# A change to a kernel

A Trainium2 kernel in raw Bass. Each change is traced through the code before it is run; then its result is given, and at the end why.

## The inputs

From the reference program:

~~~python
D_MODEL = 2048
BATCH = 1
SEQ = 256
DEPTH = 2
CHUNK = 64
EPS = 1e-6
M_HEADS = 8
M_DV = D_MODEL // 2 // M_HEADS
M_DK = M_DV // 2
M_CONV = 4
G_HEADS = 4
G_DV = D_MODEL // 2 // G_HEADS
G_DK = G_DV // 2
G_RANK = 16
G_TAU = 16.0
S5_GROUP = 16
S5_GROUPS = D_MODEL // S5_GROUP
S5_STATE = 64
D_FF = ((8 * D_MODEL) // 3 + 127) // 128 * 128
FFN_CONV = 3
M_QK = M_HEADS * M_DK
M_V = M_HEADS * M_DV
G_QK = G_HEADS * G_DK
G_V = G_HEADS * G_DV
SPLITS = (M_QK, M_QK, M_V, M_V, M_HEADS, M_HEADS, G_QK, G_QK, G_V, G_V, G_RANK)
SPLIT_IDX = tuple(np.cumsum(SPLITS)[:-1].tolist())
IN_WIDTH = sum(SPLITS)
MIX_WIDTH = M_V + G_V
N_EVEN = (DEPTH + 1) // 2
N_ODD = DEPTH // 2
kernel_name = "hybrid_mlstm_gla_s5_streaming_encoder"
~~~

The reference program's inputs, by name, type and shape:

~~~text
x: float32 [1, 256, 2048]
norm_mix: float32 [2, 2048]
norm_ffn: float32 [2, 2048]
ffn_w_up: float32 [2, 2048, 11008]
ffn_conv_w: float32 [2, 3, 11008]
ffn_conv_b: float32 [2, 11008]
ffn_w_down: float32 [2, 5504, 2048]
norm_final: float32 [2048]
w_in: float32 [1, 2048, 6176]
m_conv_w: float32 [1, 4, 1024]
m_conv_b: float32 [1, 1024]
m_b_igate: float32 [1, 8]
m_b_fgate: float32 [1, 8]
m_head_norm: float32 [1, 1024]
g_w_gate: float32 [1, 16, 512]
g_b_gate: float32 [1, 512]
g_head_norm: float32 [1, 1024]
w_out: float32 [1, 2048, 2048]
s5_lambda_re: float32 [1, 128, 64]
s5_lambda_im: float32 [1, 128, 64]
s5_log_dt: float32 [1, 128]
s5_b_re: float32 [1, 128, 64, 16]
s5_b_im: float32 [1, 128, 64, 16]
s5_c_re: float32 [1, 128, 16, 64]
s5_c_im: float32 [1, 128, 16, 64]
s5_d: float32 [1, 2048]
s5_w_glu: float32 [1, 2048, 2048]
s5_b_glu: float32 [1, 2048]
~~~

## The kernel

This version passes the check below. Parts that the changes do not touch are left out, as marked.

~~~python
import math
from contextlib import ExitStack, contextmanager
import concourse.bass as bass
from concourse import mybir
P = 128
D = 2048
L = 256
KT = D // P
FF = ((8 * D) // 3 + P - 1) // P * P
FT = FF // P
EPS = 1e-6
M_HEADS, M_DV, M_DK = 8, 128, 64
# ... lines 13 to 16 left out
S5_P, S5_N = 16, 64
S5_G = D // S5_P
PAIRS = S5_G // 2
T5 = 4
# ... lines 21 to 63 left out
        self.eng, self.sem, self.n, self.off = eng, sem, 0, 0
# ... lines 65 to 76 left out
def hybrid_encoder(nc, t, out):
    f32, f32r, i32, u32 = mybir.dt.float32, mybir.dt.float32r, mybir.dt.int32, mybir.dt.uint32
    ACT, ALU = mybir.ActivationFunctionType, mybir.AluOpType
    V, A, G, TE = nc.vector, nc.scalar, nc.gpsimd, nc.tensor
    MUL, ADD, SUB, MAX, MIN = ALU.mult, ALU.add, ALU.subtract, ALU.max, ALU.min
    ctx = ExitStack()
    with ctx:
        def sem(name):
            return ctx.enter_context(nc.semaphore(name))
        def sb(name, shape, dt=f32):
            return ctx.enter_context(nc.sbuf_tensor(name, shape, dt))
        s5_p = nc.dram_tensor("s5_p", [KT, P, 2 * 4 * S5_N], f32, kind="Internal").ap()
        s5_c = nc.dram_tensor("s5_c", [KT, P, 2 * 4 * T5 * S5_P], f32, kind="Internal").ap()
        s5_t = nc.dram_tensor("s5_t", [KT, P, T5 * S5_P * T5], f32, kind="Internal").ap()
        s5_rot = nc.dram_tensor("s5_rot", [KT, P, 2, 4 * C5], f32, kind="Internal").ap()
        u_dram = nc.dram_tensor("u_dram", [KT // 2, P, T5 * 2 * C5], f32, kind="Internal").ap()
        h = sb("h", [P, KT, L])
        raw = sb("raw", [P, RING, BW])
        hi = sb("hi", [P, RING, BW], f32r)
        lo = sb("lo", [P, RING, BW], f32r)
        gap_front = sb("gap_front", [P, 40])
        with ExitStack() as phase:
            def ph(name, shape, dt=f32):
                return phase.enter_context(nc.sbuf_tensor(name, shape, dt))
            bc_in = ph("bc_in", [P, 2, 2, 4, 2, S5_P])
# ... lines 102 to 108 stand in the diff
        xh, xl = xx[:, :, 0, :], xx[:, :, 1, :]
        gap_back = sb("gap_back", [P, 88])
        par = sb("par", [P, NCOLS])
        ident = sb("ident", [P, P])
        ones = sb("ones", [P, P])
        strip = sb("strip", [P, 2 * HEADS - 1])
        ssq = sb("ssq", [P, L])
        root_t, rstd_t = sb("root_t", [P, L // P]), sb("rstd_t", [P, L // P])
        sqt = sb("sqt", [P, L])
        rstd = sb("rstd", [P, L])
        sqt_root = sb("sqt_root", [P, L])
        ut = sb("ut", [P, 2, 4, L])
        th = sb("th", [P, 2, L])
        lowt = sb("lowt", [P, 2, L])
        sumt = sb("sumt", [P, 2, L])
        tab = sb("tab", [P, 3, 2 * L])
        cgv = sb("cgv", [P, 2, L])
# ... lines 126 to 131 left out
        steps = sb("steps", [P, T5, 2, S5_P, T5])
        skip = sb("skip", [P, KT, S5_P])
        hb_glu = sb("hb_glu", [P, KT])
        with ExitStack() as phase:
            gqk = ph("gqk", [P, 2 * G_HEADS, L])
            mqk = ph("mqk", [P, 8, L])
            vals = ph("vals", [P, 2, KT * P])
            gates = ph("gates", [P, KT, L])
            nt = ph("nt", [P, KT, L])
            decay = ph("decay", [P, G_HEADS, L])
            xk = ph("xk", [P, 2, G_HEADS, L])
            at = ph("at", [P, G_HEADS, 3, P])
            masks = ph("masks", [P, 7, P])
            a_t = ph("a_t", [P, 2, M_HEADS])
        with ExitStack() as phase:
            aa = ph("aa", [P, FT, 2, L], f32r)
            ah, al = aa[:, :, 0, :], aa[:, :, 1, :]
        with ExitStack() as phase:
            pad = ph("pad", [P, ROT_FREE, 2, L])
            rot_c = ph("rot_c", [P, PAIRS, C5])
            rot_s = ph("rot_s", [P, PAIRS, C5])
            rot_t = ph("rot_t", [P, 2, PAIRS * C5 // 2])
        with ExitStack() as phase:
            uu = ph("uu", [P, 4, 4, 4, C5])
            p_op = ph("p_op", [P, OP_SLOTS, 4 * 2, S5_N])
            rot = ph("rot", [P, ROT_SLOTS, 2, 4, C5])
            t_op = ph("t_op", [P, OP_SLOTS, 4, T5 * S5_P])
            c_op = ph("c_op", [P, OP_SLOTS, 2 * 4, T5 * S5_P])
            qq = ph("qq", [P, 2, 2, 4, C5])
            yg = ph("yg", [P, 4, 4, 4, C5])
        with ExitStack() as phase:
            fin_pad = ph("fin_pad", [P, XA, 2, L])
            fin = ph("fin", [P, KT, L])
# ... lines 165 to 167 left out
        pb = psum[2:8]
        def col(name, j=0, n=P):
            return par[0:n, COLS[name] + j:COLS[name] + j + 1]
        ones_l = ones[:, 0:1].broadcast_to([P, L])
# ... lines 172 to 183 left out
        rw = tab[:, 2, 0:L]
        x_sq = vals[:, :, :].rearrange("p a b -> p (a b)").rearrange("p (q k t) -> p q k t", q=4, k=4)
        wg = nt[0:G_RANK, 0:2, :].rearrange("p a b -> p (a b)")
        neg_m, exp_m = sqt[0:HEADS, :], ssq[0:M_HEADS, :]
        ych = uu
        xo = [ut[:, 1, :, :].rearrange("p a b -> p (a b)").rearrange("p (z m c) -> p z m c", z=4, m=4),
              tab[:, 1:3, :].rearrange("p a b -> p (a b)").rearrange("p (z m c) -> p z m c", z=4, m=4)]
        by_cos = (cgv[:, :, :].rearrange("p a (m c) -> p a m c", m=4),
                  tab[:, 0, :].rearrange("p (a m c) -> p a m c", a=2, m=4))
        by_sin = [acc[1 - o][:, :].rearrange("p (a m c) -> p a m c", a=2, m=4) for o in range(2)]
        rdat = lowt[:, :, :].rearrange("p s (m c) -> p s m c", m=4)
        states = pb[2:5]
        rr5 = rstd[:, 0:C5]
        def move_y(eng, x, m):
            k0, k1 = Y_PARTS[x]
            eng.dma_start(ych[2 * S5_P * m:2 * S5_P * (m + 1), k0 // 4, :, k0 % 4:k0 % 4 + k1 - k0, :]
# ... lines 200 to 205 stand in the diff
        z = lambda n: z5[:, n, :]
        lam = nt[:, 8, 0:3 * PAIRS].rearrange("p (a m) -> p a m", a=3)
        zv_all = nt[:, 9:16, :].rearrange("p a b -> p (a b)").rearrange("p (n v m) -> p n v m", v=2, m=PAIRS)
        zv = lambda n: zv_all[:, n - 6, :, :]
        MAGIC = 1.5 * 2.0 ** 23
        logits_new = sem("logits_new")
        params_in, gate_in, s5_in = sem("params_in"), sem("gate_in"), sem("s5_in")
        x_in = [sem(f"x_in{q}") for q in range(4)]
        sq_new, first_sum = sem("sq_new"), sem("first_sum")
        raw_full = [sem(f"raw_full{i}") for i in range(RING)]
        hi_done, lo_done, block_used = sem("hi_done"), sem("lo_done"), sem("block_used")
        tile_read = sem("tile_read")
        low_done, conv_new = sem("low_done"), sem("conv_new")
        gate_new, glu_new = sem("gate_new"), sem("glu_new")
        consts_ready, masks_ready = sem("consts_ready"), sem("masks_ready")
        act_chain, dve_chain, pool_chain = sem("act_chain"), sem("dve_chain"), sem("pool_chain")
        ssq_ready, norm_sum, norm_root = sem("ssq_ready"), sem("norm_sum"), sem("norm_root")
        last_square = sem("last_square")
        norm_diag, norm_wide = sem("norm_diag"), sem("norm_wide")
        xh_new, xl_new = sem("xh_new"), sem("xl_new")
        poly_new = sem("poly_new")
        gains_in, gl_new, qk_scaled, sum_scaled = sem("gains_in"), sem("gl_new"), sem("qk_scaled"), sem("sum_scaled")
        tanh_done = sem("tanh_done")
        qk_tap = sem("qk_tap")
        scaled_new, tap_new = sem("scaled_new"), sem("tap_new")
        a_new, ah_new, al_new = sem("a_new"), sem("ah_new"), sem("al_new")
# ... lines 232 to 242 stand in the diff
        rows_new, em_new, a_turned, a_t_new = sem("rows_new"), sem("em_new"), sem("a_turned"), sem("a_t_new")
        v_staged, v_copied = sem("v_staged"), sem("v_copied")
        gla_x, gla_e, gla_qk = sem("gla_x"), sem("gla_e"), sem("gla_qk")
        gla_mm, gla_copied = sem("gla_mm"), sem("gla_copied")
        nm_bc, xe_new, e_new, e_masked = sem("nm_bc"), sem("xe_new"), sem("e_new"), sem("e_masked")
        s_done, st_new, num_done, num_read = sem("s_done"), sem("st_new"), sem("num_done"), sem("num_read")
        rows_done, dd_new, root_rows = sem("rows_done"), sem("dd_new"), sem("root_rows")
        rr_new, rr_bc = sem("rr_new"), sem("rr_bc")
        mix_new, mixh_new, mixl_new = sem("mix_new"), sem("mixh_new"), sem("mixl_new")
        dd_square, gated_new = sem("dd_square"), sem("gated_new")
        us_new, u_out, uk_new = sem("us_new"), sem("u_out"), sem("uk_new")
        u_in = [sem(f"u_in{x}") for x in range(KT // 2)]
        p_full, c_full, t_full = ([sem(f"{x}_full{s}") for s in range(OP_SLOTS)] for x in ("p", "c", "t"))
        rot_full = [sem(f"rot_full{s}") for s in range(ROT_SLOTS)]
        x_zero = sem("x_zero")
        x_done, x_read, in_new = sem("x_done"), sem("x_read"), sem("in_new")
# ... lines 259 to 266 left out
        def act_split(a, b0, n, i, js):
            for j in js:
                s, first, per = place(b0, n, j)
                a.wait_ge(raw_full[s], 16 * first + 16 * per * i)
                if b0 + j >= RING or not isinstance(i, int):
                    a.wait_ge(block_used, b0 + j - RING + 1 + n * i)
                A.activation(hi[:, s, :], raw[:, s, :], ACT.Copy).then_inc(hi_done, 1)
# ... lines 274 to 279 left out
        def pe_tile(p, b0, n, i, j0, q, q_i, blocks, x2, ready, step=None):
            bank = acc[q % 2]
            if q >= 2 or not isinstance(q_i, int):
# ... lines 283 to 301 left out
        def low_half(a, q, used, **kw):
            a.wait_ge(block_used, used)
            A.activation(lowt[:, q % 2, :], acc[q % 2][:, L:], ACT.Copy, **kw).then_inc(low_done, 1)
# ... lines 305 to 338 left out
        def dve_diag(v, chain, n):
            v.wait_ge(norm_root, n)
            chain(V.reciprocal(rstd_t[:, :], root_t[:, :]))
            for x in range(L // P):
                last = V.tensor_scalar(rstd[:, x * P:(x + 1) * P], ident[:, :], rstd_t[:, x:x + 1], None, MUL)
# ... lines 344 to 351 left out
        def gain_high(a, layer, k, done, value):
            a.wait_ge(done, value)
            A.activation(xh_of(layer)[:, bass.ds(k, 1), :], h[:, bass.ds(k, 1), :], ACT.Copy,
                         scale=par[:, bass.ds(gain_cols[layer] + k, 1)]).then_inc(xh_new, 1)
        def gain_low(v, layer, k):
            v.wait_ge(xh_new, KT + layer * KT + k + 1)
            V.scalar_tensor_tensor(xl_of(layer)[:, bass.ds(k, 1), :], h[:, bass.ds(k, 1), :],
                                   par[:, bass.ds(gain_cols[layer] + k, 1)],
                                   xh_of(layer)[:, bass.ds(k, 1), :].bitcast(f32), MUL, SUB).then_inc(xl_new, 1)
        block = ctx.enter_context(nc.Block())
        @block.sync
        def _(sp):
            sp.dma_start(par[:, 0:KT], t["par"][:, 0:KT]).then_inc(gains_in, 16)
            def load_x(q):
                sp.dma_start(h[:, 4 * q:4 * q + 4, :], t["x"][:, 4 * q:4 * q + 4, :]).then_inc(x_in[q], 16)
            load_x(0)
            sp.dma_start(lam[:, :, :], t["lam"]).then_inc(s5_in, 16)
            def fetch(b0, n, i, j, src, width):
                s, _, _ = place(b0, n, j)
                if b0 + j >= RING or not isinstance(i, int):
                    sp.wait_ge(lo_done, b0 + j - RING + 1 + n * i)
                sp.dma_start(raw[:, s, 0:width], src).then_inc(raw_full[s], 16)
            def fetch_columns(name, b0, blocks, base=0):
# ... lines 375 to 377 left out
                with sp.Fori(1, blocks // 4) as i:
# ... lines 379 to 382 left out
            def fetch_down(name, b0, before=None, start=0):
                w = t[name]
                def pair(i):
                    for m in range(2):
                        first = isinstance(i, int) and i == 0 and m == 0
# ... lines 388 to 397 left out
                with sp.Fori(start, KT // 2) as i:
                    pair(i)
            def load_bc(i, s):
                kt = 2 * i + s
                if isinstance(i, int):
                    sp.wait_ge(x_free, 1)
                else:
                    sp.wait_ge(s5_kt_new, kt - 1)
                    sp.wait_ge(s5_pt_new, kt - 1)
                for part, name in enumerate(("s5_b", "s5_c")):
                    sp.dma_start(bc_in[:, s, part, :, :, :].rearrange("p m a n -> p (m a n)"),
                                 t[name][:, bass.ds(kt * 4 * 2 * S5_P, 4 * 2 * S5_P)]).then_inc(bc_full[s], 16)
# ... lines 410 to 416 left out
            sp.dma_start(par[:, KT:], t["par"][:, KT:]).then_inc(params_in, 16)
            sp.dma_start(wg, t["g_w_gate"]).then_inc(gate_in, 16)
# ... lines 419 to 423 left out
            for j in range(2):
                fetch(B_GLU, 4, 0, j, w[j, :, :], BW)
            def load_u(x):
                sp.wait_ge(u_out, 16 * (x + 1))
                sp.dma_start(uu[:, x // 2, :, x % 2 * 2:x % 2 * 2 + 2, :].rearrange("p m k c -> p m (k c)"),
                             u_dram[x, :, :].rearrange("(m x) (j n) -> (x j) m n", m=4, j=T5)).then_inc(u_in[x], 16)
            def load_p(kt):
                s = kt % OP_SLOTS
                sp.wait_ge(s5_dma_p, 32 * (kt + 1))
                if kt >= OP_SLOTS:
                    sp.wait_ge(x_done, kt - OP_SLOTS + 1)
                sp.dma_start(p_op[:, s, :, :].rearrange("p x n -> p (x n)"), s5_p[kt, :, :]).then_inc(p_full[s], 16)
            def load_rot(kt):
                s = kt % ROT_SLOTS
                if kt >= ROT_SLOTS:
                    sp.wait_ge(xo_new, kt - ROT_SLOTS + 1)
                sp.dma_start(rot[:, s, :, :, :].rearrange("p a m c -> p a (m c)"),
# ... lines 441 to 447 stand in the diff
                             ).then_inc(t_full[s], 16)
            def load_c(kt):
                s = kt % OP_SLOTS
                sp.wait_ge(s5_dma_c[kt % 2], 16 * (kt // 2 + 1))
                if kt >= OP_SLOTS:
                    sp.wait_ge(y_done, kt - OP_SLOTS + 1)
                sp.dma_start(c_op[:, s, :, :].rearrange("p x n -> p (x n)"), s5_c[kt, :, :]).then_inc(c_full[s], 16)
            def freed(groups):
                sp.wait_ge(block_used, B_GLU - len(DOWN_BLOCKS) + groups)
            freed(1)
            for x in range(KT // 2 - 1):
                load_u(x)
            freed(2)
            for kt in range(4):
                load_p(kt)
            freed(3)
            for kt in range(4):
# ... lines 465 to 492 left out
            sp.wait_ge(yg_pair, KT // 2)
            for m in range(2, 4):
                move_y(sp, len(Y_PARTS) - 1, m)
            sp.wait_ge(ys_in[len(Y_PARTS) - 1], 64)
            for j in range(2, 4):
                fetch(B_GLU, 4, 1, j, w[4 + j, :, :], BW)
            with sp.Fori(2, KT // 2) as i:
# ... lines 500 to 503 left out
            for q, (k0, k1) in enumerate(OUT_PARTS):
                sp.wait_ge(fin_new, q + 1)
                sp.dma_start(out[:, k0:k1, :], fin[:, k0:k1, :]).then_inc(out_sem, 16)
            sp.wait_ge(out_sem, 16 * len(OUT_PARTS))
        @block.gpsimd
        def _(g):
            chain = Chain(g, pool_chain)
            chain(G.memset(ident[:, :], 0.0))
            chain(G.affine_select(out=ident[:, :], in_=ident[:, :], compare_op=ALU.not_equal, fill=1.0,
# ... lines 513 to 525 left out
            for part in LN2:
                chain(G.tensor_scalar(z(12), z(1), -part, None, MUL))
# ... lines 528 to 547 left out
            chain(G.memset(rtmp[:, 0, 0:S5_P], 0.0))
            for x in range(P // S5_P):
                chain(G.tensor_tensor(rtmp[:, 0, 0:S5_P], rtmp[:, 0, 0:S5_P],
                                      ident[:, S5_P * x:S5_P * (x + 1)], ADD))
# ... lines 552 to 560 left out
            for part in TWO_PI:
                chain(G.tensor_scalar(z(12), z(1), -part, None, MUL))
# ... lines 563 to 585 left out
            def gla_exponents(m):
# ... lines 587 to 591 left out
                mid = b[:, :, 0, n - 1:n].broadcast_to([P, G_HEADS * L // (2 * n), n])
# ... lines 593 to 633 left out
            chain(G.tensor_tensor(skip[:, :, :], rtmp[:, 0, 0:S5_P].unsqueeze(1).broadcast_to([P, KT, S5_P]),
                                  par[:, COLS["s5_d"]:COLS["s5_d"] + KT].unsqueeze(2).broadcast_to([P, KT, S5_P]),
# ... lines 636 to 642 left out
            def turns(n, m0, m1):
# ... lines 644 to 646 left out
                gr, gi = (rho[:, 0, part, pr].unsqueeze(2).broadcast_to([P, m1 - m0, n]) for part in range(2))
# ... lines 648 to 664 left out
            for part, x in enumerate((rot_c, rot_s)):
                G.tensor_scalar(x[:, :, MID + 1], rho[:, 1, part, :], 1.0, None, MUL)
                ins = G.tensor_scalar(rho[:, 0, part, :], rho[:, 1, part, :], 1.0, None, MUL)
# ... lines 668 to 671 left out
            for i in range(KT - 1):
                g.wait_ge(tile_read, Q_OUT + 1 + i)
                chain(G.tensor_tensor(sqt[:, :], h[:, i, :], h[:, i, :], MUL))
                if i == 0:
                    chain(G.tensor_scalar(ssq[:, :], sqt[:, :], 1.0, None, MUL))
                else:
                    ins = G.tensor_tensor(ssq[:, :], ssq[:, :], sqt[:, :], ADD)
                    if i < KT - 2:
                        chain(ins)
                    else:
                        ins.then_inc(ssq_ready, 1)
                if i == 1:
                    next_unit()
                if i == 2:
                    chain(turns(16, 0, PAIRS // 2))
            chain(turns(16, PAIRS // 2, PAIRS))
            next_unit()
# ... lines 689 to 695 stand in the diff
            g.wait_ge(al_new, FT)
            chain(G.memset(bd[:, :, :, :, :], 0.0))
            chain(G.memset(ssq[:, :], 0.0))
            def input_powers(kt):
                s = kt % 2
                g.wait_ge(bc_full[s], 32 * (kt // 2) + 32)
                if kt >= 2:
                    g.wait_ge(s5_bd_new, kt - 1)
                    g.wait_ge(s5_kt_turned, kt - 1)
                pairs = slice(4 * kt, 4 * kt + 4)
                br, bi = bc_in[:, s, 0, :, 0, :], bc_in[:, s, 0, :, 1, :]
                fr, fi = (coef[:, part, pairs].unsqueeze(2).broadcast_to([P, 4, S5_P]) for part in range(2))
                for x, (b, f) in enumerate(((br, fr), (bi, fi), (br, fi), (bi, fr))):
                    ins = G.tensor_tensor(bb[:, x], b, f, MUL)
                chain(ins)
                G.tensor_tensor(bbar[:, s, :, 0, :], bb[:, 0], bb[:, 1], SUB)
                G.tensor_tensor(bbar[:, s, :, 1, :], bb[:, 2], bb[:, 3], ADD).then_inc(s5_b_new, 1)
                g.wait_ge(s5_b_new, kt + 1)
                for part in range(2):
                    for d in range(2):
                        ins = G.tensor_tensor(
                            pq_pt[:, d], bbar[:, s, :, d, :].unsqueeze(3).broadcast_to([P, 4, S5_P, T5]),
                            pow_in[:, pairs, :, (part + d) % 2].unsqueeze(2).broadcast_to([P, 4, S5_P, T5]), MUL)
                    chain(ins)
                    o = pt[:, s, :, part, :].rearrange("p m (c r) -> p m c r", c=S5_P)
                    ins = G.tensor_tensor(o, pq_pt[:, 0], pq_pt[:, 1], ADD if part else SUB)
                    if part == 0:
                        chain(ins)
                    else:
                        ins.then_inc(s5_pt_new, 1)
                        g.wait_ge(s5_pt_new, kt + 1)
            def tile_squares(kt):
                g.wait_ge(tile_read, Q_DN0 + 1 + kt)
                x = h[:, kt, :]
                chain(G.tensor_tensor(sqt[:, :], x, x, MUL))
                ins = G.tensor_tensor(ssq[:, :], ssq[:, :], sqt[:, :], ADD)
                if kt == KT - 1:
                    ins.then_inc(ssq_ready, 1)
# ... lines 734 to 743 stand in the diff
            g.wait_ge(rr5_new, 1)
            for q in (1, 2):
                for x in (2 * q, 2 * q + 1):
                    g.wait_ge(u_in[x], 16)
# ... lines 748 to 753 stand in the diff
                if kt >= 2:
                    g.wait_ge(y_done, kt - 1)
                for a in range(2):
                    ins = G.tensor_tensor(xo[o][:, 2 * a:2 * a + 2, :, 1:], qq[:, o, :, :, 0:C5 - 1],
                                          rot[:, s, a, :, 0:C5 - 1].unsqueeze(1).broadcast_to([P, 2, 4, C5 - 1]), MUL)
                chain(ins)
                G.tensor_tensor(xo[o][:, 0, :, 1:], xo[o][:, 0, :, 1:], xo[o][:, 3, :, 1:], SUB).then_inc(xo_new, 1)
            pool_squares(g, chain, 4, 0, glu_new)
            pool_squares(g, chain, 5, Q_DN1)
        @block.scalar
        def _(a):
            chain = Chain(a, act_chain)
            def x_high(q):
                for k in range(4 * q, 4 * q + 4):
                    gain_high(a, -1, k, x_in[q], 16)
            def x_square(q):
                A.activation(x_sq[:, q, :, :], h[:, 4 * q:4 * q + 4, :], ACT.Square).then_inc(sq_new, 1)
            a.wait_ge(consts_ready, 1)
            A.activation(sqt_root[:, 0:1], ones[:, 0:1], ACT.Copy)
# ... lines 773 to 816 left out
            def qk_first_tap(i, m):
                a.wait_ge(qk_scaled, 1 + m + 2 * i)
                base = COLS["mconv"] + 5 * (2 * i + m)
                A.activation(cg[:, :], sumt[:, (1 + m) % 2, :], ACT.Identity, scale=par[:, bass.ds(base + 3, 1)],
                             bias=par[:, bass.ds(base + 4, 1)]).then_inc(qk_tap, 1)
            def qk_silu(i, m):
                a.wait_ge(conv_new, 1 + m + 2 * i)
                A.activation(mqk[:, bass.ds(2 * i + m, 1), :], cgv[:, 0:1, :], ACT.Silu).then_inc(tanh_done, 1)
# ... lines 825 to 843 left out
            for i in range(8):
# ... lines 845 to 848 left out
                if i % 2 == 1:
                    g = i // 2
                    a.wait_ge(block_used, B_IN + 34 + V_BLOCKS * (g + 1))
                    A.activation(vals[:, 1, 4 * P * g:4 * P * (g + 1)], (pb[5] if g % 2 == 0 else acc[1])[:, :],
                                 ACT.Copy, scale=rstd_t[:, 1:2]).then_inc(v_copied, 1)
            def numerators(m):
                a.wait_ge(num_done, m + 1)
                if m < M_HEADS:
                    if m >= 1:
                        a.wait_ge(rows_done, m)
                    A.activation(nt[:, m, :], pb[4][:, 0:L], ACT.Copy)
                    A.activation(sq[:, 0:L], pb[4][:, 0:L], ACT.Square).then_inc(num_read, 1)
                else:
# ... lines 862 to 864 left out
                    A.activation(nt[:, x:x + 2, :], bank[:, :].rearrange("p (a b) -> p a b", a=2), ACT.Copy)
# ... lines 866 to 892 left out
            def mix_high(q):
                a.wait_ge(mix_new, 2 * q + 2)
                A.activation(ah[:, 4 * q:4 * q + 4, :], nt[:, 4 * q:4 * q + 4, :], ACT.Copy).then_inc(mixh_new, 1)
# ... lines 896 to 910 left out
            def ffn(b_up, b_dn, q_up, n, layer):
# ... lines 912 to 915 left out
                def first_tap(i, m, o):
                    a.wait_ge(scaled_new, 2 * layer * FT + 1 + m + 2 * i)
                    if not isinstance(i, int) or i > 0:
                        a.wait_ge(a_new, layer * FT + i)
                    base = COLS[f"up{layer}"] + 8 * i + 4 * m
                    A.activation(o[:, :], sumt[:, (q_up + m) % 2, :], ACT.Identity,
                                 scale=par[:, bass.ds(base + 2, 1)],
                                 bias=par[:, bass.ds(base + 3, 1)]).then_inc(tap_new, 1)
                def high(i, to, at):
                    a.wait_ge(a_new, layer * FT + i + 1)
                    A.activation(to[:, bass.ds(i - at, 1), 0, :], th[:, 1:2, :], ACT.Copy).then_inc(ah_new, 1)
                def up_pair(i, to, at, last=False):
                    low_half(a, q_up, b_up + 2 + 4 * i)
                    if isinstance(i, int) and i == 0:
# ... lines 930 to 943 left out
                if layer == 0:
                    up_pair(1, aa, 0)
                    a.wait_ge(rot_new, 1)
                    A.activation(rot_c[:, :, 1:MID], rot_c[:, :, C5 - 1:MID:-1], ACT.Copy)
                    up_pair(2, aa, 0)
                    A.activation(rot_s[:, :, 1:MID], rot_s[:, :, C5 - 1:MID:-1], ACT.Copy,
                                 scale=-1.0).then_inc(rot_whole, 1)
                    a.wait_ge(rot_whole, 1)
                    with a.Fori(3, KT + 3) as i:
                        up_pair(i, aa, 0)
                        for part, x in enumerate((rot_c, rot_s)):
                            a.dma_start(s5_rot[bass.ds(i - 3, 1), :, part, :].squeeze(0),
                                        x[:, bass.ds(4 * i - 12, 4), :].rearrange("p m c -> p (m c)")
# ... lines 957 to 984 left out
                else:
                    def final_gain(k):
                        a.wait_ge(tile_read, Q_DN1 + 1 + k)
                        A.activation(fin[:, bass.ds(k, 1), :], h[:, bass.ds(k, 1), :], ACT.Copy,
                                     scale=par[:, bass.ds(COLS["g_final"] + k, 1)]).then_inc(fin_gain, 1)
                    def down(i, m, end):
                        act_split(a, b_dn + LEAD_DN, 12, i, range(6 * m, 6 * m + 2))
                        if m == 1 or not (isinstance(i, int) and i == 0):
# ... lines 993 to 1002 left out
            def store_c(i, s):
                kt = 2 * i + s
                a.wait_ge(s5_kt_new, kt + 1)
                a.dma_start(s5_c[kt, :, :], cp[:, s, :, :, :].rearrange("p a m n -> p (a m n)")
                            ).then_inc(s5_dma_c[s], 16)
            def gained(i, s):
                kt = 2 * i + s
                a.wait_ge(tile_read, Q_DN0 + 1 + kt)
                A.activation(us[:, :, bass.ds(kt, 1), :].squeeze(2),
                             h[:, bass.ds(kt, 1), :].squeeze(1).rearrange("p (c j) -> p j c", j=T5), ACT.Copy,
                             scale=par[:, bass.ds(COLS["g_mix1"] + kt, 1)]).then_inc(us_new, 1)
            def store_u(i):
                a.wait_ge(us_new, 2 * i + 2)
                if not (isinstance(i, int) and i == 0):
                    a.wait_ge(u_out, 16 * i)
                a.dma_start(u_dram[i, :, :].rearrange("p (j n) -> p j n", j=T5),
                            us[:, :, bass.ds(2 * i, 2), :].rearrange("p j k c -> p j (k c)")).then_inc(u_out, 16)
            def diagonal(i, s):
                kt = 2 * i + s
                a.wait_ge(s5_b_new, kt + 1)
                if not (isinstance(i, int) and i == 0):
                    a.wait_ge(s5_kt_turned, kt - 1)
                for two in range(2):
                    r = slice(S5_N * two, S5_N * (two + 1))
                    ins = A.activation(bd[r, s, :, :, S5_P * two:S5_P * (two + 1)], bbar[r, s, :, :, :], ACT.Copy)
                ins.then_inc(s5_bd_new, 1)
            def store_p_t(i, s):
                kt = 2 * i + s
# ... lines 1031 to 1042 stand in the diff
                for part in range(2):
# ... lines 1044 to 1050 stand in the diff
                last_kt = (i, 0) if m else (i - 1, 1)
                if not (first and m == 0):
                    gained(*last_kt)
                diagonal(i, m)
                act_split(a, B_DN0 + LEAD_DN, 12, i, range(6 * m + 2, 6 * m + 4))
                if not (first and m == 0):
                    store_c(*last_kt)
                if not first and m == 0:
                    store_u(i - 1)
                glu_next = isinstance(i, int) and 2 * i + m == KT - 1
                act_split(a, B_DN0 + LEAD_DN, 12, i, range(6 * m + 4, 6 * m + (5 if glu_next else 6)))
                if not (first and m == 0):
                    store_p_t(*last_kt)
            ffn(B_UP0, B_DN0, Q_UP0, 2, 0)
            def steps_of(kt):
                if kt >= 2:
                    a.wait_ge(q_new, kt - 1)
                A.activation(rdat[:, kt % 2, :, 1:], r_step[:, 4 * kt:4 * kt + 4].unsqueeze(2).broadcast_to(
                    [P, 4, C5 - 1]), ACT.Copy).then_inc(r_new, 1)
# ... lines 1070 to 1077 left out
                    move_y(a, x, m)
            def gelu_high(x):
                k0, k1 = Y_PARTS[x]
                a.wait_ge(ys_in[x], 64)
                A.activation(tiles(xh, k0, k1), ych[:, k0 // 4, :, k0 % 4:k0 % 4 + k1 - k0, :], ACT.Copy).then_inc(glh_new, 1)
            def gate(i, m):
                low_half(a, Q_GLU + m, B_GLU + 2 * m + 2 + 8 * i)
                a.wait_ge(tile_read, Q_GLU + 1 + m + 4 * i)
                A.activation(th[:, m % 2, :], sumt[:, (Q_GLU + m) % 2, :], ACT.Tanh, scale=0.5,
                             bias=hb_glu[:, bass.ds(4 * i + m, 1)]).then_inc(tanh_done, 1)
            a.wait_ge(x_zero, 1)
            steps_of(0)
            steps_of(1)
            for kt in range(KT + 2):
                if kt >= 3 and kt % 2 == 1:
                    gelu((kt - 3) // 2)
                    if kt in (5, 9, 13, 15, 17):
# ... lines 1095 to 1102 stand in the diff
                if kt in (10, 14):
                    gelu_high((kt - 10) // 4)
                if kt == 15:
                    gelu_high(2)
                    act_split(a, B_GLU + LEAD, 8, 0, range(0, 2))
                    gelu_high(3)
            act_split(a, B_GLU + LEAD, 8, 0, range(2, 3))
            gelu_high(4)
            gate(0, 0)
            def glu_tile(i, m):
                if m != 1 or not isinstance(i, int):
                    act_split(a, B_GLU + LEAD, 8, i, range(2 * m, 2 * m + 1))
                gain_high(a, 1, 4 * i + m - 1, glu_new, 4 * i + m)
                act_split(a, B_GLU + LEAD, 8, i, range(2 * m + 1, 2 * m + 2))
                gate(i, m)
            for m in range(1, 4):
                glu_tile(0, m)
# ... lines 1120 to 1125 left out
        def _(v):
# ... lines 1127 to 1156 left out
            def gqk_scaled(n0, n1):
                v.wait_ge(tile_read, 1 + n1)
                x = gqk[:, n0:n1, :]
                V.tensor_tensor(x, x, rw.unsqueeze(1).broadcast_to([P, n1 - n0, L]), MUL)
# ... lines 1161 to 1216 left out
            def qk_taps(i, m):
                v.wait_ge(qk_tap, 1 + m + 2 * i)
                x, base = sumt[:, (1 + m) % 2, :], COLS["mconv"] + 5 * (2 * i + m)
                for d in range(1, 4):
                    ins = V.scalar_tensor_tensor(cg[:, d:L], x[:, 0:L - d], par[:, bass.ds(base + 3 - d, 1)],
# ... lines 1222 to 1261 left out
            def gla_copy(m):
# ... lines 1263 to 1271 left out
                mask = (masks[:, m - 1, :] if m < 8 else ident[:, :]).bitcast(u32)
                for x in range(2):
                    ins = V.copy_predicated(at[:, 2 * x:2 * x + 2, 0::2, :],
                                            mask.unsqueeze(1).unsqueeze(1).broadcast_to([P, 2, 2, P]),
# ... lines 1276 to 1310 left out
            def mixed(x):
# ... lines 1312 to 1315 left out
                else:
                    r = pb[5 if x < 6 else 2][:, x % 2 * L:x % 2 * L + L].unsqueeze(1).broadcast_to([P, 2, L])
# ... lines 1318 to 1389 left out
            def ffn(b_up, b_dn, q_up, q_dn, n, layer):
# ... lines 1391 to 1402 left out
                def taps(i, m, o):
                    v.wait_ge(tap_new, 2 * layer * FT + 1 + m + 2 * i)
                    x, base = sumt[:, (q_up + m) % 2, :], COLS[f"up{layer}"] + 8 * i + 4 * m
                    for d in (1, 2):
                        ins = V.scalar_tensor_tensor(o[:, d:L], x[:, 0:L - d], par[:, bass.ds(base + 2 - d, 1)],
# ... lines 1408 to 1415 left out
                def low(i, to, at):
                    v.wait_ge(ah_new, layer * FT + 1 + i)
                    V.tensor_tensor(to[:, bass.ds(i - at, 1), 1, :], th[:, 1:2, :],
                                    to[:, bass.ds(i - at, 1), 0, :].bitcast(f32), SUB).then_inc(al_new, 1)
                def up_pair(i, to, at, last=False):
                    whole(i, 0)
                    if isinstance(i, int) and i == 0:
# ... lines 1423 to 1468 left out
            def output_products(i, s, part):
                kt = 2 * i + s
                cr, ci = bc_in[:, s, 1, :, 0, :], bc_in[:, s, 1, :, 1, :]
                for d, (x, y) in enumerate(((cr, 2 * part), (ci, 1 - part))):
                    last = V.tensor_tensor(
                        pq_cp[:, d], x.unsqueeze(3).broadcast_to([P, 4, S5_P, T5]),
                        powers[:, bass.ds(4 * kt, 4), 0:T5, y].unsqueeze(2).broadcast_to([P, 4, S5_P, T5]), MUL)
                last.then_inc(s5_cq_new, 1)
            def output_sum(i, s, part):
                o = cp[:, s, part, :, :].rearrange("p m (c r) -> p m c r", c=S5_P)
                return V.tensor_tensor(o, pq_cp[:, 0], pq_cp[:, 1], SUB)
            def down_and_form(i, s):
                kt = 2 * i + s
                first = isinstance(i, int) and i == 0
# ... lines 1483 to 1497 left out
                glu_next = isinstance(i, int) and 2 * i + s == KT - 1
# ... lines 1499 to 1507 left out
            def scaled(q, k0, k1):
# ... lines 1509 to 1511 left out
                V.tensor_tensor(x, x, rr5.unsqueeze(1).unsqueeze(1).broadcast_to([P, 4, k1 - k0, C5]),
                                MUL).then_inc(uk_new, 1)
            def rotate_in(kt):
# ... lines 1515 to 1520 left out
                for a, to in enumerate((by_cos[o], by_sin[o])):
                    ins = V.tensor_tensor(to, x, rot[:, s, a, :, :].unsqueeze(1).broadcast_to([P, 2, 4, C5]), MUL)
# ... lines 1523 to 1528 left out
            def scan(kt):
# ... lines 1530 to 1534 left out
                for part in range(2):
                    ins = V.tensor_tensor_scan(qq[:, o, part, :, :].rearrange("p m c -> p (m c)"),
                                               rdat[:, o, :, :].rearrange("p m c -> p (m c)"),
                                               by_sin[o][:, 1 - part].rearrange("p m c -> p (m c)"), 0.0, MUL, ADD)
                ins.then_inc(q_new, 1)
            def last_states():
# ... lines 1541 to 1543 left out
                for a in range(2):
                    ins = V.tensor_tensor(xo[o][:, 2 * a:2 * a + 2, :, 1:], qq[:, o, :, :, 0:C5 - 1],
                                          rot[:, slot, a, :, 0:C5 - 1].unsqueeze(1).broadcast_to([P, 2, 4, C5 - 1]), MUL)
# ... lines 1547 to 1553 left out
            def gated(i, m):
                joined(v, Q_GLU + m, N_GLU + 1 + m + 4 * i).then_inc(tile_read, 1)
                v.wait_ge(tanh_done, 24 + FT + 1 + m + 4 * i)
                chain(V.scalar_tensor_tensor(cg[:, :].rearrange("p (j c) -> p j c", j=T5),
                                             th[:, m % 2, :].rearrange("p (j c) -> p j c", j=T5), 1.0,
                                             ych[:, bass.ds(i, 1), :, m, :].squeeze(1), ADD, MUL))
                hv = h[:, bass.ds(4 * i + m, 1), :].squeeze(1).rearrange("p (c j) -> p j c", j=T5)
# ... lines 1561 to 1586 left out
            def glu_tile(i, m):
                if m != 1 or not isinstance(i, int):
# ... lines 1589 to 1600 left out
            for k0, k1 in OUT_PARTS:
                v.wait_ge(fin_gain, k1)
                x = fin[:, k0:k1, :]
                V.tensor_tensor(x, x, pb[5][:, L:].unsqueeze(1).broadcast_to([P, k1 - k0, L]), MUL).then_inc(fin_new, 1)
        @block.tensor
        def _(p):
# ... lines 1607 to 1669 left out
            for half in range(2):
                last = TE.transpose(pb[3][:, half * M_HEADS:(half + 1) * M_HEADS],
                                    rows[:, 3, half * P:(half + 1) * P], ident[0:M_HEADS, 0:M_HEADS])
# ... lines 1673 to 1697 left out
            def scores(m):
# ... lines 1699 to 1705 left out
                TE.matmul(pb[s][:, 0:L], ident[0:HEADS, m:m + 1].broadcast_to([HEADS, P]), neg_m,
# ... lines 1707 to 1712 left out
            def squares(m):
                p.wait_ge(num_read, m + 1)
                if m < M_HEADS:
                    TE.matmul(pb[5][0:HEADS, L:], select(m), sq[:, 0:L], start=False,
                              stop=m == M_HEADS - 1, skip_group_check=True).then_inc(rows_done, 1)
                else:
                    for e in range(2):
                        last = TE.matmul(pb[2][G_ROW:ROWS, 0:L], select(m - M_HEADS), tab[:, m % 2, e * L:(e + 1) * L],
                                         start=m == M_HEADS and e == 0, stop=m == HEADS - 1 and e == 1,
                                         skip_group_check=True)
                    last.then_inc(rows_done, 1)
            def mlstm_head(m):
# ... lines 1725 to 1732 left out
                TE.matmul(pb[5][0:HEADS, 0:L], select(m), s0, start=m == 0, stop=m == M_HEADS - 1,
                          skip_group_check=True)
                TE.matmul(pb[5][0:HEADS, P:L], select(m), s1, start=False, stop=m == M_HEADS - 1,
                          skip_group_check=True)
                TE.matmul(pb[4][:, 0:L], vals[:, 0, vs], s0, start=True, stop=True)
                TE.matmul(pb[4][:, P:L], vals[:, 1, vs], s1, start=False, stop=True,
                          skip_group_check=True).then_inc(num_done, 1)
            def gla_head(m):
                bank = pb[4 - m % 2]
                for e in range(2):
# ... lines 1743 to 1745 left out
                    last = TE.matmul(bank[:, e * L + P:(e + 1) * L], vals[:, 1, vs], at[:, m, 2, :],
                                     start=False, stop=True, skip_group_check=True)
# ... lines 1748 to 1771 left out
            for x in range(4):
                bank = pb[(0, 1, 3, 4)[x]]
                for e in range(2):
                    m = 2 * x + e
                    last = TE.matmul(bank[:, e * L:(e + 1) * L], ident[0:M_HEADS, m:m + 1].broadcast_to([M_HEADS, P]),
                                     rr[0:M_HEADS, :], start=True, stop=True)
                last.then_inc(rr_bc, 1)
            for m in range(G_HEADS):
                last = TE.matmul(pb[5 if m < 2 else 2][:, m % 2 * L:m % 2 * L + L],
                                 ident[G_ROW:ROWS, G_ROW + m:G_ROW + m + 1].broadcast_to([HEADS, P]),
# ... lines 1782 to 1824 left out
                        down(i, 1)
                    return
                for s in range(2):
                    down(0, s)
                    kt_turn(0, s, s == 1)
                with p.Fori(1, KT // 2) as i:
                    for s in range(2):
                        down(i, s)
                        kt_turn(i, s, True)
            halves = [slice(S5_N * two, S5_N * (two + 1)) for two in range(2)]
            def kt_turn(i, s, wait):
                kt = 2 * i + s
                p.wait_ge(s5_kt_new, kt + 1)
                p.wait_ge(s5_pt_new, kt + 1)
                p.wait_ge(s5_bd_new, kt + 1)
                if wait:
                    p.wait_ge(s5_p_out, kt)
# ... lines 1842 to 1850 stand in the diff
                last.then_inc(s5_kt_turned, 1)
            ffn(B_UP0, B_DN0, Q_UP0, Q_DN0, 2, 0)
            p.wait_ge(ssq_ready, 2)
            for j in range(T5):
                last = TE.matmul(pb[5][:, 0:C5], steps[:, j, :, :, :].rearrange("p w q r -> p (w q r)"),
                                 ssq[:, :].rearrange("p (c j) -> p j c", j=T5)[:, j], start=j == 0, stop=j == T5 - 1)
            last.then_inc(norm_sum, 1)
            def chunk_states(kt):
                s = kt % OP_SLOTS
                p.wait_ge(p_full[s], 16 * (kt // OP_SLOTS) + 16)
                if kt < 4 or kt >= 12:
                    p.wait_ge(uk_new, kt // 2 + 1 if kt < 4 else 3)
                else:
                    p.wait_ge(uk_pool, kt // 4)
                if kt >= 3:
                    p.wait_ge(x_read, kt - 2)
                for part in range(2):
                    for m in range(4):
                        for r in halves:
                            last = TE.matmul(states[(kt + 1) % 3][r, part * L + m * C5:part * L + (m + 1) * C5],
                                             p_op[r, s, 4 * part + m, :], uu[r, kt // 4, m, kt % 4, :],
                                             start=True, stop=True)
                last.then_inc(x_done, 1)
            def chunk_outputs(kt):
# ... lines 1875 to 1879 left out
                for m in range(4):
                    for r in halves:
                        TE.matmul(bank[r, cols[m]], t_op[r, s, m, :], uu[r, kt // 4, m, kt % 4, :],
                                  start=o == 0 and m == 0, stop=False, skip_group_check=True)
# ... lines 1884 to 1888 left out
                for m in range(4):
                    for x, part in ((0, 0), (1, 1), (2, 1)):
                        for r in halves:
                            last = TE.matmul(bank[r, cols[m]], c_op[r, s, 4 * part + m, :], xo[o][r, x, m, :],
                                             start=False, stop=x == 2, skip_group_check=True)
# ... lines 1894 to 1896 left out
            p.wait_ge(s5_p_out, KT)
# ... lines 1898 to 2011 left out
~~~

## The check

Each version is built for the chip and then run in the instruction-level simulator with its race detector on. The run must end, and the outputs must be finite and agree with the reference within bounds. A version can fail by a data race, a semaphore race, a deadlock, NaN or inf, wrong values, a read of memory that it has not written, or a refusal by the build. The simulator fills memory that was never written with NaN and refuses most reads of bytes that still belong to an earlier tile.

## Change 1, to the kernel above

~~~diff
--- before.py
+++ after.py
@@ -102,7 +102,7 @@
             pt = ph("pt", [P, 2, 4, 2, T5 * S5_P])
             cp = ph("cp", [P, 2, 2, 4, T5 * S5_P])
             bbar = ph("bbar", [P, 2, 4, 2, S5_P])
-            k_win = ph("k_win", [P, T5, S5_P, T5])
+            k_win = ph("k_win", [P, 2, T5 * (S5_P * T5 + 1)])
             pow_in = ph("pow_in", [P, PAIRS, T5, 2])
             us = ph("us", [P, T5, KT, C5])
         xx = sb("xx", [P, KT, 2, L], f32r)
@@ -200,6 +200,8 @@
                           .rearrange("p j k c -> p j (k c)"),
                           yg[:, k0 // 4, m, k0 % 4:k0 % 4 + k1 - k0, :].rearrange("p k c -> p (k c)")
                           ).then_inc(ys_in[x], 16)
+        def window(s):
+            return k_win[:, s, 0:T5 * S5_P * T5].rearrange("p (j c r) -> p j c r", j=T5, c=S5_P)
         def tiles(x, k0, k1):
             return x[:, k0:k1, :].rearrange("p k (j c) -> p j k c", j=T5)
         z5 = nt[:, 2:8, :].rearrange("p a b -> p (a b)").rearrange("p (n m) -> p n m", m=PAIRS)
@@ -232,11 +234,11 @@
         fin_gain = sem("fin_gain")
         fin_new, out_sem = sem("fin_new"), sem("out_sem")
         s5_kt_new, s5_kt_turned = sem("s5_kt_new"), sem("s5_kt_turned")
-        s5_p_out, x_free = sem("s5_p_out"), sem("x_free")
+        s5_p_out, x_free, k_added = sem("s5_p_out"), sem("x_free"), sem("k_added")
         s5_dt_new, s5_cq_new = sem("s5_dt_new"), sem("s5_cq_new")
         s5_b_new, s5_pt_new, s5_bd_new = sem("s5_b_new"), sem("s5_pt_new"), sem("s5_bd_new")
         bc_full = [sem("bc_full0"), sem("bc_full1")]
-        s5_dma_p, s5_dma_t = sem("s5_dma_p"), sem("s5_dma_t")
+        s5_dma_p, s5_dma_t = sem("s5_dma_p"), [sem(f"s5_dma_t{s}") for s in range(2)]
         s5_dma_c = [sem("s5_dma_c0"), sem("s5_dma_c1")]
         rot_new, rot_whole, rot_out = sem("rot_new"), sem("rot_whole"), sem("rot_out")
         z_done, neg2_new, ln_done, lf_new = sem("z_done"), sem("neg2_new"), sem("ln_done"), sem("lf_new")
@@ -441,7 +443,7 @@
                              s5_rot[kt, :, :, :]).then_inc(rot_full[s], 16)
             def load_t(kt):
                 s = kt % OP_SLOTS
-                sp.wait_ge(s5_dma_t, 16 * (kt + 1))
+                sp.wait_ge(s5_dma_t[kt % 2], 16 * (kt // 2 + 1))
                 if kt >= OP_SLOTS:
                     sp.wait_ge(y_done, kt - OP_SLOTS + 1)
                 sp.dma_start(t_op[:, s, :, :], s5_t[kt, :, :].rearrange("(m x) (j n) -> (x j) m n", m=4, j=T5)
@@ -689,7 +691,7 @@
             G.tensor_scalar(rot_c[:, :, 0], rho[:, 0, 0, :], 1.0, None, MUL)
             G.tensor_scalar(rot_s[:, :, 0], rho[:, 0, 1, :], -1.0, None, MUL).then_inc(rot_new, 1)
             g.wait_ge(block_used, B_DN0)
-            G.memset(k_win[:, :, :, :], 0.0).then_inc(x_free, 1)
+            G.memset(k_win[:, :, :], 0.0).then_inc(x_free, 1)
             for j in range(T5):
                 ins = G.tensor_scalar(pow_in[:, :, j, :], powers[:, :, T5 - j, 0:2], 1.0, None, MUL)
             chain(ins)
@@ -734,10 +736,15 @@
                     g.wait_ge(ssq_ready, 2)
                 else:
                     chain(ins)
+            def add_skip(kt):
+                g.wait_ge(s5_p_out, kt + 1)
+                x = k_win[:, kt % 2, :].rearrange("p (j x) -> p j x", j=T5)[:, :, 0:T5 * S5_P:T5]
+                G.tensor_tensor(x, x, skip[:, kt, :].unsqueeze(1).broadcast_to([P, T5, S5_P]), ADD).then_inc(k_added, 1)
             for kt in range(KT):
                 input_powers(kt)
                 if kt >= 1:
                     tile_squares(kt - 1)
+                    add_skip(kt - 1)
             tile_squares(KT - 1)
             for x in xo:
                 chain(G.memset(x.rearrange("p z m c -> p (z m) c")[:, 0:3 * 4, 0], 0.0))
@@ -748,6 +755,7 @@
                 x = uu[:, q, :, :, :]
                 G.tensor_tensor(x, x, rr5.unsqueeze(1).unsqueeze(1).broadcast_to([P, 4, 4, C5]),
                                 MUL).then_inc(uk_pool, 1)
+            add_skip(KT - 1)
             for kt in range(KT - 1):
                 s, o = kt % ROT_SLOTS, kt % 2
                 g.wait_ge(q_new, kt + 1)
@@ -1031,12 +1039,13 @@
                 a.wait_ge(s5_kt_turned, kt + 1)
                 if not (isinstance(i, int) and kt == 0):
                     a.wait_ge(s5_dma_p, 32 * kt)
-                    a.wait_ge(s5_dma_t, 16 * kt)
+                if not (isinstance(i, int) and i == 0):
+                    a.wait_ge(s5_dma_t[s], 16 * i)
                 A.activation(pt_t.rearrange("p (w m n) -> p m w n", w=2, m=4),
                              pb[0][:, :].rearrange("p (m w n) -> p m w n", m=4, w=2), ACT.Copy)
                 k = pb[2][:, 0:S5_P * T5].rearrange("p (c r) -> p c r", r=T5)
                 for j in range(T5):
-                    ins = A.activation(k_win[:, j, :, j:T5], k[:, :, 0:T5 - j], ACT.Copy)
+                    ins = A.activation(window(s)[:, j, :, j:T5], k[:, :, 0:T5 - j], ACT.Copy)
                 ins.then_inc(s5_p_out, 1)
                 a.wait_ge(s5_p_out, kt + 1)
                 half = 4 * S5_N
@@ -1044,7 +1053,12 @@
                     a.dma_start(s5_p[kt, :, half * part:half * (part + 1)].rearrange("(w x) n -> x w n", w=2),
                                 pt_t[S5_N * part:S5_N * (part + 1), :].rearrange("x (w n) -> x w n", w=2)
                                 ).then_inc(s5_dma_p, 16)
-                a.dma_start(s5_t[kt, :, :], k_win[:, :, :, :].rearrange("p j c r -> p (j c r)")).then_inc(s5_dma_t, 16)
+                if not (isinstance(i, int) and kt == 0):
+                    store_t(*((i, 0) if s else (i - 1, 1)))
+            def store_t(i, s):
+                kt = 2 * i + s
+                a.wait_ge(k_added, kt + 1)
+                a.dma_start(s5_t[kt, :, :], k_win[:, s, 0:T5 * S5_P * T5]).then_inc(s5_dma_t[s], 16)
             def down_and_store(i, m):
                 act_split(a, B_DN0 + LEAD_DN, 12, i, range(6 * m, 6 * m + 2))
                 first = isinstance(i, int) and i == 0
@@ -1095,8 +1109,11 @@
                         move_part((5, 9, 13, 15, 17).index(kt), range(2 if kt == 17 else 4))
                 if kt + 2 < KT:
                     steps_of(kt + 2)
+                if kt == 1:
+                    store_t(KT // 2 - 1, 1)
                 if kt == 10:
-                    a.wait_ge(s5_dma_t, 16 * KT)
+                    for x in range(2):
+                        a.wait_ge(s5_dma_t[x], 8 * KT)
                     a.wait_ge(u_out, 8 * KT)
                     for x in range(2):
                         a.wait_ge(s5_dma_c[x], 8 * KT)
@@ -1842,9 +1859,7 @@
                 for m in range(4):
                     for part in range(2):
                         TE.matmul(pb[2][32 * m:32 * m + 32, 0:T5 * S5_P], bd[:, s, m, part, :],
-                                  cp[:, s, part, m, :], start=part == 0, stop=False, skip_group_check=True)
-                TE.matmul(pb[2][:, 0:S5_P * T5].rearrange("p (c r) -> p c r", r=T5)[:, :, 0], ident[:, :],
-                          skip[:, bass.ds(kt, 1), :].squeeze(1), start=False, stop=True, skip_group_check=True)
+                                  cp[:, s, part, m, :], start=part == 0, stop=part == 1, skip_group_check=True)
                 for m in range(4):
                     last = TE.transpose(pb[0][:, m * P:(m + 1) * P], pt[:, s, m, :, :].rearrange("p a n -> p (a n)"),
                                         ident[:, :])
~~~

### Trace

1. The hunks in order.
 - `k_win` goes from `[P, T5, S5_P, T5]` to `[P, 2, T5 * (S5_P * T5 + 1)]`, inside the phase that lies under `xx`.
 - `window(s)` views the first 256 elements of slot s as (j c r).
 - New semaphore `k_added`; `s5_dma_t` becomes a pair.
 - `load_t` waits on the parity semaphore.
 - The Pool memset covers the whole new `k_win`.
 - New Pool function `add_skip`, called for kt-1 in the tile loop and for KT-1 after the `uk_pool` loop.
 - `store_p_t` waits per parity, writes `window(s)`, and stores the previous tile through the new `store_t`.
 - The ACT scan loop gains `store_t(KT // 2 - 1, 1)` at kt 1 and waits for both parities at kt 10.
 - PE loses the `ident` by `skip` matmul into `pb[2]`; `stop` moves to part 1.

2. Space. With C5 = 64, the old phase in bytes per partition is bc_in 2048, pt 4096, cp 4096, bbar 1024, k_win 1024, pow_in 2048, us 16384, which sums to 30720. The new k_win is 2·260·4 = 2080, so the sum is 31776. `xx` over the same bytes is 16·2·256·4 = 32768. The phase still ends inside `xx`, so nothing spills onto `gap_back` and `par`.

3. Moved bytes. `us` now covers 15392 to 31776, reaching half of xx tile 15, which it formerly missed. Can a write hit a tile PE still reads? `g.wait_ge(block_used, B_DN0)` precedes the Pool writes. ACT writes `us` in `gained`, after `tile_read >= Q_DN0 + 1 + kt`, a down-projection result that follows all the up-projection reads. The next writer of `xh` is `gelu_high`, first at kt 10, after `u_out` 128 and both `s5_dma_t` at 128. Sixteen stores in two parities give 8·16 = 128 each, so this is exact.

4. Does the strided add hit the right elements? In the window, (j, c, r) sits at 64j + 4c + r. The old skip was added to k at r = 0, and `window(s)[:, j, :, j:T5]` copies that column to r = j, at 65j + 4c. The view splits 260 into 4 rows of 65 and takes `0:T5 * S5_P:T5`, giving 65j + 4c for c in 0..15. For j = 0 these are 0 to 60, for j = 3 they are 195 to 255. The diagonal matches, and the four pad elements are never read. The operand `skip[:, kt, :]` broadcast over j is [P, 4, 16], the same shape. Values per partition match an identity product.

5. First-write check. The entries r < j hold the memset zeros, in both slots, and ACT never writes them. The memset increments `x_free`; SP waits for that before `load_bc`, whose `bc_full` gates Pool, then `s5_pt_new`, PE, `s5_kt_turned`, and finally the ACT copy. That chain orders the memset before the first `window(0)` and `window(1)` writes. `skip` was written by Pool itself through the chain.

6. PE accumulation. Part 0 has `start=True` for each m, output partitions 32m to 32m+31, and part 1 adds. The Trainium skill's PSUM page says the start clears bits per bank and 32-partition quadrant, so the four groups are independent. Removing the third matmul leaves each group closed at part 1. ACT still waits on `s5_kt_turned`, attached to the last transpose, later in PE order; matmuls complete in program order by the tensor engine page.

7. Window slot reuse by ACT, Pool and DMA.
 - kt 0: ACT writes slot 0 and increments `s5_p_out` to 1; no `store_t` yet. Pool `add_skip(0)` waits `s5_p_out >= 1`, increments `k_added` to 1.
 - kt 1: ACT writes slot 1 without a wait, then `store_t(0, 0)` waits `k_added >= 1` and issues on `s5_dma_t[0]`.
 - kt 2 (i = 1, s = 0): waits `s5_dma_t[0] >= 16`, the store of kt 0, then rewrites slot 0; then `store_t(0, 1)` waits `k_added >= 2`.
 - kt 9 (i = 4, s = 1): waits `s5_dma_t[1] >= 64`, four stores 1, 3, 5, 7.
 - kt 15: waits 112, seven stores through 13, then stores 14.
 Each rewrite follows the completed read of that slot, and the Pool add precedes that read. Two stores of one parity are never in flight together, so a count of 16 cannot be filled by a neighbour.

8. `load_t` waits `s5_dma_t[kt % 2] >= 16 * (kt // 2 + 1)`: kt 0 needs 16 on parity 0, kt 7 needs 64 on parity 1, kt 15 needs 128. Store kt is number kt // 2 + 1 of its parity, so the counts agree.

9. Can ACT and Pool wait on each other? ACT in `store_p_t(kt)` needs `k_added >= kt`, from Pool's trip kt: `input_powers(kt)`, `tile_squares(kt - 1)`, `add_skip(kt - 1)`. The first is already past when ACT gets there, as `diagonal(kt)` waited `s5_b_new >= kt + 1`. The second needs `tile_read >= Q_DN0 + kt`, below what `gained(kt)` waited for. The third needs `s5_p_out >= kt`, from ACT's earlier call. In the other direction Pool trip kt + 1 needs `s5_bd_new >= kt` and `s5_kt_turned >= kt`, both earlier than ACT's present place. No cycle.

10. The tail. `add_skip(15)` follows `rr5_new` and `u_in[2..5]`, then needs `s5_p_out >= 16`. PE's `p.wait_ge(s5_p_out, KT)` stands before most of the scan products, so that increment likely belongs before ACT's scan loop; the call's own line is left out. ACT at kt 1 first passes `steps_of(3)`, `q_new >= 2`, then waits `k_added >= 16`. Pool's path there needs DVE, PE and SP loads of u fed by earlier `store_u` calls, not the ACT scan loop. SP needs `s5_dma_t[1] = 128` only for `load_t(15)`, whose slot also needs earlier `y_done`; t for early tiles is stored already. The hang suspicion ends here.

11. Neighbours of `add_skip` on Pool: `tile_squares` before it touches `sqt` and `ssq`, and `input_powers` after it touches `bb`, `bbar`, `pt`, `pq_pt`; none is `k_win` or `skip`. Pool reads and writes only SBUF, so the add is legal there. ACT's in-order copies share the increment on the last, the ordering the DMA already needed. `pt_t` keeps its own wait `s5_dma_p >= 32 * kt`. Two more semaphores are added; the total cannot be formed from the printed lines, but the growth is small.

12. Weighing. No fault was met. The riskiest new access is Pool's in-place add on a slot that ACT rewrites two tiles later; it is closed by `a.wait_ge(k_added, kt + 1)` before the store and `a.wait_ge(s5_dma_t[s], 16 * i)` before the rewrite. The remaining doubt is the left-out call sites after the ACT loop. The forecast is a pass.

Verdict before the run: it passes the check (chance of passing: 90 in 100).

### Result

The version passed the check. It also gave the right result on a Trainium2 chip.

## Why change 1 passed

A near version failed with a semaphore race:

~~~text
SemaphoreRace: SP (I-568) waits for semaphore $163 s5_dma_t >= 240, which can be met by Activation (I-3507) (incremented it to 240) and also by Activation (I-3516) (incremented it to 256): on hardware the wait may pass after either.
~~~

From that version to this one:

~~~diff
--- before.py
+++ after.py
@@ -239,5 +239,5 @@
         s5_b_new, s5_pt_new, s5_bd_new = sem("s5_b_new"), sem("s5_pt_new"), sem("s5_bd_new")
         bc_full = [sem("bc_full0"), sem("bc_full1")]
-        s5_dma_p, s5_dma_t = sem("s5_dma_p"), sem("s5_dma_t")
+        s5_dma_p, s5_dma_t = sem("s5_dma_p"), [sem(f"s5_dma_t{s}") for s in range(2)]
         s5_dma_c = [sem("s5_dma_c0"), sem("s5_dma_c1")]
         rot_new, rot_whole, rot_out = sem("rot_new"), sem("rot_whole"), sem("rot_out")
@@ -444,5 +444,5 @@
             def load_t(kt):
                 s = kt % OP_SLOTS
-                sp.wait_ge(s5_dma_t, 16 * (kt + 1))
+                sp.wait_ge(s5_dma_t[kt % 2], 16 * (kt // 2 + 1))
                 if kt >= OP_SLOTS:
                     sp.wait_ge(y_done, kt - OP_SLOTS + 1)
@@ -1040,6 +1040,6 @@
                 if not (isinstance(i, int) and kt == 0):
                     a.wait_ge(s5_dma_p, 32 * kt)
-                if not (isinstance(i, int) and kt <= 1):
-                    a.wait_ge(s5_dma_t, 16 * (kt - 1))
+                if not (isinstance(i, int) and i == 0):
+                    a.wait_ge(s5_dma_t[s], 16 * i)
                 A.activation(pt_t.rearrange("p (w m n) -> p m w n", w=2, m=4),
                              pb[0][:, :].rearrange("p (m w n) -> p m w n", m=4, w=2), ACT.Copy)
@@ -1059,5 +1059,5 @@
                 kt = 2 * i + s
                 a.wait_ge(k_added, kt + 1)
-                a.dma_start(s5_t[kt, :, :], k_win[:, s, 0:T5 * S5_P * T5]).then_inc(s5_dma_t, 16)
+                a.dma_start(s5_t[kt, :, :], k_win[:, s, 0:T5 * S5_P * T5]).then_inc(s5_dma_t[s], 16)
             def down_and_store(i, m):
                 act_split(a, B_DN0 + LEAD_DN, 12, i, range(6 * m, 6 * m + 2))
@@ -1113,5 +1113,6 @@
                     store_t(KT // 2 - 1, 1)
                 if kt == 10:
-                    a.wait_ge(s5_dma_t, 16 * KT)
+                    for x in range(2):
+                        a.wait_ge(s5_dma_t[x], 8 * KT)
                     a.wait_ge(u_out, 8 * KT)
                     for x in range(2):
~~~

The easiest place to break was the completion count of the `s5_t` stores, because the change delays each store by one tile and sends the last after the loop. In the near version ACT, at tile 15, waits `s5_dma_t` >= 224, meaning stores 0 to 13, then issues store 14. Nothing makes ACT wait for store 14 before `store_t(KT // 2 - 1, 1)` issues store 15 on the same semaphore. Both can be in flight, so SP's wait for 240, which is `load_t(14)`, can be met by either. The message names exactly that pair: increments to 240 and to 256. The rule is in the message and in the Trainium skill's DMA page: with two DMAs in flight on one semaphore, a wait for the first's count can pass early.

Here store 14 counts on `s5_dma_t[0]` and store 15 on `s5_dma_t[1]`. Before store 14, ACT waits at tile 14 for 16·7 = 112 (stores 0 to 12, even). Before store 15, it waits at tile 15 for 112 (stores 1 to 13, odd). Each parity thus has at most one store in flight, and `load_t(14)`, `load_t(15)` and the kt 10 waits ask for 128, the eighth store of a parity. In the kernel before the change, `a.wait_ge(s5_dma_t, 16 * kt)` kept one store in flight.

The trace in hindsight. Step 7 decided it: "Two stores of one parity are never in flight together". Its counts 16, 64 and 112 recount correctly, as do step 8's 16, 64 and 128. It did not say that stores 14 and 15 may overlap, though the parity split covers that.

Step 7, false: "ACT writes slot 1 without a wait". At kt 1 the code still waits `s5_kt_turned` >= 2 and `s5_dma_p` >= 32; only the `s5_dma_t` wait asks for nothing yet (16·0). The conclusion stands.

Step 10 rested partly on left-out lines: the last `store_p_t` call and the order of SP's loads. The passing run settles that and the semaphore total left open in step 11. Steps 2 and 4 recount correctly. Step 9 gives too weak a reason for `input_powers(kt)` being past: Pool raises `s5_b_new` partway through that call. What shows the call's last result is `s5_kt_turned` >= kt + 1, since PE first waits `s5_pt_new` >= kt + 1. Its counts and its conclusion stand.

To carry over. When a change delays DMA stores or adds a last one after a loop, check that, wherever a wait counts one store but not the next on its semaphore, the next is issued only after the earlier one's full count has been waited for, the last pair included.
